# Moving the convolution-constant setup later in the first head, on the tensor, vector and scalar engines

A Trainium2 kernel in raw Bass, reviewed for correctness before it was run.

## The reference

~~~python
import math
import jax, jax.numpy as jnp
from jax import lax
import numpy as np
D_MODEL = 1024
BATCH = 1
SEQ = 512
DEPTH = 1
DEC_BATCH = 8
DEC_SEQ = 8
PAST_LEN = 4096
PAGE_SIZE = 128
HG_HEADS = 8
HG_DK = D_MODEL // HG_HEADS
HG_DV = HG_DK
HG_WIDTH = HG_HEADS * HG_DK
HG_CHUNK = 32
NSA_HEADS = 16
NSA_HD = D_MODEL // NSA_HEADS
NSA_KV_HEADS = 4
NSA_GROUP = NSA_HEADS // NSA_KV_HEADS
NSA_WIDTH = NSA_HEADS * NSA_HD
KV_WIDTH = NSA_KV_HEADS * NSA_HD
N_NSA_BRANCH = 3
CMP_BLOCK = 32
SEL_BLOCK = 64
SEL_TOPK = 8
WINDOW = 512
Q_BLOCK = 128
SEL_Q_BLOCK = 64
FORCE_BONUS = 1.0e4
ATT_SCALE = NSA_HD ** -0.5
N_BRANCH = 2
D_FF = 2816
CONV_W = 3
EPS = 1e-6
NEG = -1e30
IN_SPLITS = (HG_WIDTH,) * 4 + (NSA_WIDTH,) + (KV_WIDTH,) * 6 + (NSA_HEADS * N_NSA_BRANCH, N_BRANCH * D_MODEL)
IN_COLS = sum(IN_SPLITS)
IN_OFFSETS = [int(o) for o in np.cumsum(IN_SPLITS)[:-1]]
kernel_name = 'hybrid_hgrn2_nsa_convffn_step'
def rmsnorm(x, g):
    x32 = x.astype(jnp.float32)
    y = x32 * lax.rsqrt(jnp.mean(x32 * x32, axis=-1, keepdims=True) + EPS)
    return (y * g.astype(jnp.float32)).astype(x.dtype)
def masked_softmax(s, mask):
    s = jnp.where(mask, s.astype(jnp.float32), NEG)
    e = jnp.where(mask, jnp.exp(s - jnp.max(s, axis=-1, keepdims=True)), 0.0)
    return e / jnp.maximum(jnp.sum(e, axis=-1, keepdims=True), 1e-30)
def mixer_inputs(x, g_pre, w_in):
    h = rmsnorm(x, g_pre)
    return jnp.split(h @ w_in, IN_OFFSETS, axis=-1)
def stack_kv(k, v):
    B, T = k.shape[:2]
    return jnp.stack([k.reshape(B, T, NSA_KV_HEADS, NSA_HD), v.reshape(B, T, NSA_KV_HEADS, NSA_HD)], axis=2)
def hgrn2_scan(q, logf, k, v, s0):
    B, T, H, _ = q.shape
    C = math.gcd(T, HG_CHUNK)
    N = T // C
    f32 = jnp.float32
    rs = lambda a: a.astype(f32).reshape(B, N, C, H, a.shape[-1]).transpose(1, 0, 3, 2, 4)
    qc, gc, kc, vc = rs(q), rs(logf), rs(k), rs(v)
    b = jnp.cumsum(gc, axis=3)
    b_last = b[:, :, :, -1:, :]
    q_in = qc * jnp.exp(b)
    k_out = kc * jnp.exp(b_last - b)
    q_rel = qc * jnp.exp(b - b_last)
    causal = jnp.tril(jnp.ones((C, C), dtype=bool))
    attn = jnp.where(causal, jnp.einsum('nbhtk,nbhsk->nbhts', q_rel, k_out), 0.0)
    o_intra = jnp.einsum('nbhts,nbhsv->nbhtv', attn, vc)
    chunk_update = jnp.einsum('nbhsk,nbhsv->nbhkv', k_out, vc)
    decay = jnp.exp(b_last[:, :, :, 0, :])
    def step(S, inp):
        d, u = inp
        return d[..., None] * S + u, S
    s_final, s_prev = lax.scan(step, s0.astype(f32), (decay, chunk_update))
    o_inter = jnp.einsum('nbhtk,nbhkv->nbhtv', q_in, s_prev)
    o = (o_intra + o_inter).transpose(1, 0, 3, 2, 4).reshape(B, T, H, v.shape[-1])
    return o, s_final
def hgrn2_branch(hq, hf, hi, hg, lb, norm_g, s0):
    B, T = hq.shape[:2]
    f32 = jnp.float32
    heads = lambda a: a.reshape(B, T, HG_HEADS, -1)
    lbh = lb.reshape(HG_HEADS, HG_DK)
    z = heads(hf).astype(f32)
    logf = jnp.log(lbh + (1.0 - lbh) * jax.nn.sigmoid(z))
    k = (1.0 - lbh) * jax.nn.sigmoid(-z)
    o, s_new = hgrn2_scan(jax.nn.silu(heads(hq)), logf, k, heads(hi), s0)
    o = rmsnorm(o, norm_g) * jax.nn.silu(heads(hg).astype(f32))
    return o.reshape(B, T, HG_WIDTH).astype(hq.dtype), s_new
def gqa_attend(q, k, v, mask):
    s = jnp.einsum('bntgrd,bnsgd->bngrts', q, k) * ATT_SCALE
    p = masked_softmax(s, mask)
    return jnp.einsum('bngrts,bnsgd->bntgrd', p.astype(v.dtype), v), p
def block_means(rows):
    B, L = rows.shape[:2]
    nc = L // CMP_BLOCK
    blk = rows[:, :nc * CMP_BLOCK].astype(jnp.float32).reshape((B, nc, CMP_BLOCK) + rows.shape[2:])
    return blk.mean(axis=2).astype(rows.dtype)
def compressed_branch(qg, kc, q_pos):
    nc = kc.shape[1]
    blk_end = (jnp.arange(nc) + 1) * CMP_BLOCK - 1
    mask = blk_end[None, :] <= q_pos[:, None]
    o, p = gqa_attend(qg[:, None], kc[:, None, :, 0], kc[:, None, :, 1], mask)
    return o[:, 0], p[:, 0].sum(axis=2)
def select_blocks(imp, q_pos, n_sel):
    B, G, T, nc = imp.shape
    ratio = SEL_BLOCK // CMP_BLOCK
    imp = jnp.pad(imp, ((0, 0), (0, 0), (0, 0), (0, n_sel * ratio - nc))).reshape(B, G, T, n_sel, ratio).sum(-1)
    blk = jnp.arange(n_sel)[None, :]
    cur = (q_pos // SEL_BLOCK)[:, None]
    forced = (blk == 0) | (blk == cur)
    score = jnp.where(blk <= cur, imp + jnp.where(forced, FORCE_BONUS, 0.0), NEG)
    top, idx = lax.top_k(score, min(SEL_TOPK, n_sel))
    return idx, top > NEG / 2
def sel_attend(qg, kv, idx, valid, q_pos):
    B, G, T, K = idx.shape
    k = kv[..., 0, :].reshape(B, G, T, K * SEL_BLOCK, NSA_HD)
    v = kv[..., 1, :].reshape(B, G, T, K * SEL_BLOCK, NSA_HD)
    key_pos = (idx[..., None] * SEL_BLOCK + jnp.arange(SEL_BLOCK)).reshape(B, G, T, K * SEL_BLOCK)
    mask = jnp.repeat(valid, SEL_BLOCK, axis=-1) & (key_pos <= q_pos[:, None])
    s = jnp.einsum('btgrd,bgtsd->bgrts', qg, k) * ATT_SCALE
    p = masked_softmax(s, mask[:, :, None])
    return jnp.einsum('bgrts,bgtsd->btgrd', p.astype(v.dtype), v)
def window_prompt(qg, kvw):
    B, T = qg.shape[:2]
    qb = math.gcd(T, Q_BLOCK)
    nqb = T // qb
    span = WINDOW + qb
    kv_pad = jnp.pad(kvw, ((0, 0), (WINDOW, 0), (0, 0), (0, 0), (0, 0)))
    rows = jnp.arange(nqb)[:, None] * qb + jnp.arange(span)[None, :]
    kvb = kv_pad[:, rows]
    key_pos = rows - WINDOW
    q_pos = jnp.arange(T).reshape(nqb, qb)
    d = q_pos[:, :, None] - key_pos[:, None, :]
    mask = (key_pos[:, None, :] >= 0) & (d >= 0) & (d < WINDOW)
    o, _ = gqa_attend(qg.reshape(B, nqb, qb, NSA_KV_HEADS, NSA_GROUP, NSA_HD),
                      kvb[:, :, :, 0], kvb[:, :, :, 1], mask[None, :, None, None])
    return o.reshape(B, T, NSA_KV_HEADS, NSA_GROUP, NSA_HD)
def window_sample(qg, win_buf, kvw_new, q_pos):
    wb = win_buf.shape[1]
    kv = jnp.concatenate([win_buf.astype(kvw_new.dtype), kvw_new], axis=1)
    key_pos = PAST_LEN - wb + jnp.arange(kv.shape[1])
    d = q_pos[:, None] - key_pos[None, :]
    mask = (d >= 0) & (d < WINDOW)
    o, _ = gqa_attend(qg[:, None], kv[:, None, :, 0], kv[:, None, :, 1], mask)
    return o[:, 0], kv[:, -wb:]
def nsa_combine(o_c, o_s, o_w, ngate):
    B, T = o_c.shape[:2]
    g = jax.nn.sigmoid(ngate.astype(jnp.float32)).reshape(B, T, NSA_KV_HEADS, NSA_GROUP, N_NSA_BRANCH)
    o = g[..., 0:1] * o_c + g[..., 1:2] * o_s + g[..., 2:3] * o_w
    return o.reshape(B, T, NSA_WIDTH).astype(o_c.dtype)
def nsa_prompt(nq, kvc, kvs, kvw, ngate):
    B, T = nq.shape[:2]
    qg = nq.reshape(B, T, NSA_KV_HEADS, NSA_GROUP, NSA_HD)
    q_pos = jnp.arange(T)
    o_c, imp = compressed_branch(qg, block_means(kvc), q_pos)
    n_sel = -(-T // SEL_BLOCK)
    idx, valid = select_blocks(imp, q_pos, n_sel)
    k_top = idx.shape[-1]
    sel_blocks = jnp.pad(kvs, ((0, 0), (0, n_sel * SEL_BLOCK - T), (0, 0), (0, 0), (0, 0))).reshape(
        B, n_sel, SEL_BLOCK, 2, NSA_KV_HEADS, NSA_HD)
    b_idx = jnp.arange(B)[:, None, None, None]
    g_idx = jnp.arange(NSA_KV_HEADS)[None, :, None, None]
    qb = math.gcd(T, SEL_Q_BLOCK)
    nqb = T // qb
    def sweep(args):
        q_blk, idx_blk, valid_blk, pos_blk = args
        kv = sel_blocks[b_idx, idx_blk, :, :, g_idx, :]
        return sel_attend(q_blk, kv, idx_blk, valid_blk, pos_blk)
    o_s = lax.map(sweep, (qg.reshape(B, nqb, qb, NSA_KV_HEADS, NSA_GROUP, NSA_HD).swapaxes(0, 1),
                          idx.reshape(B, NSA_KV_HEADS, nqb, qb, k_top).transpose(2, 0, 1, 3, 4),
                          valid.reshape(B, NSA_KV_HEADS, nqb, qb, k_top).transpose(2, 0, 1, 3, 4),
                          q_pos.reshape(nqb, qb)))
    o_s = o_s.swapaxes(0, 1).reshape(B, T, NSA_KV_HEADS, NSA_GROUP, NSA_HD)
    o_w = window_prompt(qg, kvw)
    return nsa_combine(o_c, o_s, o_w, ngate)
def nsa_sample(nq, kvc, kvs, kvw, ngate, pool_c, pool_s, win_buf, page_table):
    B, T = nq.shape[:2]
    qg = nq.reshape(B, T, NSA_KV_HEADS, NSA_GROUP, NSA_HD)
    q_pos = PAST_LEN + jnp.arange(T)
    past_c = pool_c[page_table].reshape(B, PAST_LEN, 2, NSA_KV_HEADS, NSA_HD)
    kc = jnp.concatenate([block_means(past_c).astype(kvc.dtype), block_means(kvc)], axis=1)
    o_c, imp = compressed_branch(qg, kc, q_pos)
    n_sel = -(-(PAST_LEN + T) // SEL_BLOCK)
    idx, valid = select_blocks(imp, q_pos, n_sel)
    bpp = PAGE_SIZE // SEL_BLOCK
    n_past_blk = PAST_LEN // SEL_BLOCK
    pool_blk = pool_s.reshape(-1, SEL_BLOCK, 2, NSA_KV_HEADS, NSA_HD)
    b_idx = jnp.arange(B)[:, None, None, None]
    g_idx = jnp.arange(NSA_KV_HEADS)[None, :, None, None]
    pidx = jnp.minimum(idx, n_past_blk - 1)
    phys = page_table[b_idx, pidx // bpp] * bpp + pidx % bpp
    n_new_blk = -(-T // SEL_BLOCK)
    new_blk = jnp.pad(kvs, ((0, 0), (0, n_new_blk * SEL_BLOCK - T), (0, 0), (0, 0), (0, 0))).reshape(
        B, n_new_blk, SEL_BLOCK, 2, NSA_KV_HEADS, NSA_HD)
    nidx = jnp.clip(idx - n_past_blk, 0, n_new_blk - 1)
    kv_sel = jnp.where((idx < n_past_blk)[..., None, None, None],
                       pool_blk[phys, :, :, g_idx, :].astype(kvs.dtype),
                       new_blk[b_idx, nidx, :, :, g_idx, :])
    o_s = sel_attend(qg, kv_sel, idx, valid, q_pos)
    o_w, win_new = window_sample(qg, win_buf, kvw, q_pos)
    return nsa_combine(o_c, o_s, o_w, ngate), win_new
def merge_out(o_hg, o_nsa, mgate, w_out):
    B, T = o_hg.shape[:2]
    g = jax.nn.sigmoid(mgate.astype(jnp.float32)).reshape(B, T, N_BRANCH, D_MODEL)
    u = g[:, :, 0] * o_hg + g[:, :, 1] * o_nsa
    return u.astype(o_hg.dtype) @ w_out
def conv_ffn(h, w_up, conv_w, conv_b, w_down, buf):
    T = h.shape[1]
    up = h @ w_up
    ext = jnp.concatenate([buf.astype(up.dtype), up], axis=1)
    c = conv_b + ext[:, 0:T] * conv_w[0]
    for j in range(1, CONV_W):
        c = c + ext[:, j:j + T] * conv_w[j]
    a, b = jnp.split(c, 2, axis=-1)
    return (jax.nn.silu(a) * b) @ w_down, ext[:, T:]
def setup_inputs(seed: int = 0) -> dict:
    key = jax.random.key(seed)
    ks = jax.random.split(key, 24)
    f32 = jnp.float32
    n_pages = PAST_LEN // PAGE_SIZE
    n_used = DEC_BATCH * n_pages
    n_pool = (5 * n_used + 3) // 4
    wb = min(WINDOW, PAST_LEN)
    nrm = lambda k, shape, s: jax.random.normal(k, shape, f32) * s
    page_table = jax.random.permutation(ks[0], n_pool)[:n_used].reshape(DEC_BATCH, n_pages).astype(jnp.int32)
    return {
        'x_prompt': nrm(ks[1], (BATCH, SEQ, D_MODEL), 1.0),
        'x_sample': nrm(ks[2], (DEC_BATCH, DEC_SEQ, D_MODEL), 1.0),
        'cache_cmp_kv': nrm(ks[3], (DEPTH, n_pool, PAGE_SIZE, 2, NSA_KV_HEADS, NSA_HD), 1.0),
        'cache_sel_kv': nrm(ks[4], (DEPTH, n_pool, PAGE_SIZE, 2, NSA_KV_HEADS, NSA_HD), 1.0),
        'page_table': page_table,
        'state_win_kv': nrm(ks[5], (DEPTH, DEC_BATCH, wb, 2, NSA_KV_HEADS, NSA_HD), 1.0),
        'state_hgrn': nrm(ks[6], (DEPTH, DEC_BATCH, HG_HEADS, HG_DK, HG_DV), 0.5),
        'state_conv': nrm(ks[7], (DEPTH, DEC_BATCH, CONV_W - 1, 2 * D_FF), 1.0),
        'w_in': nrm(ks[8], (DEPTH, D_MODEL, IN_COLS), D_MODEL ** -0.5),
        'hg_lb_logits': nrm(ks[9], (DEPTH + 1, HG_WIDTH), 0.1),
        'hg_norm_g': 1.0 + nrm(ks[10], (DEPTH, HG_DV), 0.05),
        'w_out': nrm(ks[11], (DEPTH, D_MODEL, D_MODEL), D_MODEL ** -0.5),
        'w_up': nrm(ks[12], (DEPTH, D_MODEL, 2 * D_FF), D_MODEL ** -0.5),
        'conv_w': nrm(ks[13], (DEPTH, CONV_W, 2 * D_FF), 0.5),
        'conv_b': nrm(ks[14], (DEPTH, 2 * D_FF), 0.01),
        'w_down': nrm(ks[15], (DEPTH, D_FF, D_MODEL), D_FF ** -0.5),
        'g_pre_mix': 1.0 + nrm(ks[16], (DEPTH, D_MODEL), 0.05),
        'g_post_mix': 1.0 + nrm(ks[17], (DEPTH, D_MODEL), 0.05),
        'g_pre_ffn': 1.0 + nrm(ks[18], (DEPTH, D_MODEL), 0.05),
        'g_post_ffn': 1.0 + nrm(ks[19], (DEPTH, D_MODEL), 0.05),
    }
def reference(x_prompt, x_sample, cache_cmp_kv, cache_sel_kv, page_table, state_win_kv, state_hgrn, state_conv,
              w_in, hg_lb_logits, hg_norm_g, w_out, w_up, conv_w, conv_b, w_down,
              g_pre_mix, g_post_mix, g_pre_ffn, g_post_ffn):
    B, T = x_prompt.shape[:2]
    DB = x_sample.shape[0]
    lbs = jnp.cumsum(jax.nn.softmax(hg_lb_logits.astype(jnp.float32), axis=0), axis=0)
    xp, xs = x_prompt, x_sample
    cmp_p, cmp_s, sel_p, sel_s, win_p, win_s, hg_p, hg_s, cv_p, cv_s = ([] for _ in range(10))
    for l in range(DEPTH):
        hq, hf, hi, hg, nq, kc, vc, ksl, vsl, kw, vw, ng, mg = mixer_inputs(xp, g_pre_mix[l], w_in[l])
        o_hg, s_hg = hgrn2_branch(hq, hf, hi, hg, lbs[l], hg_norm_g[l],
                                  jnp.zeros((B, HG_HEADS, HG_DK, HG_DV), jnp.float32))
        kvc, kvs, kvw = stack_kv(kc, vc), stack_kv(ksl, vsl), stack_kv(kw, vw)
        o_nsa = nsa_prompt(nq, kvc, kvs, kvw, ng)
        xp = xp + rmsnorm(merge_out(o_hg, o_nsa, mg, w_out[l]), g_post_mix[l])
        f_out, cbuf = conv_ffn(rmsnorm(xp, g_pre_ffn[l]), w_up[l], conv_w[l], conv_b[l], w_down[l],
                               jnp.zeros((B, CONV_W - 1, 2 * D_FF), xp.dtype))
        xp = xp + rmsnorm(f_out, g_post_ffn[l])
        cmp_p.append(kvc)
        sel_p.append(kvs)
        win_p.append(kvw[:, -min(WINDOW, T):])
        hg_p.append(s_hg)
        cv_p.append(cbuf)
        hq, hf, hi, hg, nq, kc, vc, ksl, vsl, kw, vw, ng, mg = mixer_inputs(xs, g_pre_mix[l], w_in[l])
        o_hg, s_hg = hgrn2_branch(hq, hf, hi, hg, lbs[l], hg_norm_g[l], state_hgrn[l])
        kvc, kvs, kvw = stack_kv(kc, vc), stack_kv(ksl, vsl), stack_kv(kw, vw)
        o_nsa, wbuf = nsa_sample(nq, kvc, kvs, kvw, ng, cache_cmp_kv[l], cache_sel_kv[l], state_win_kv[l], page_table)
        xs = xs + rmsnorm(merge_out(o_hg, o_nsa, mg, w_out[l]), g_post_mix[l])
        f_out, cbuf = conv_ffn(rmsnorm(xs, g_pre_ffn[l]), w_up[l], conv_w[l], conv_b[l], w_down[l], state_conv[l])
        xs = xs + rmsnorm(f_out, g_post_ffn[l])
        cmp_s.append(kvc)
        sel_s.append(kvs)
        win_s.append(wbuf)
        hg_s.append(s_hg)
        cv_s.append(cbuf)
    return (xp, xs,
            jnp.stack(cmp_p), jnp.stack(cmp_s),
            jnp.stack(sel_p), jnp.stack(sel_s),
            jnp.stack(win_p), jnp.stack(win_s),
            jnp.stack(hg_p), jnp.stack(hg_s),
            jnp.stack(cv_p), jnp.stack(cv_s))
_drawn_inputs = setup_inputs
def setup_inputs(seed=0):
    import zlib
    import numpy as np
    out = dict(_drawn_inputs(seed))
    spreads = {}
    factors = {'conv_b': 6.082}
    for name, (base, spread) in spreads.items():
        noise = np.random.default_rng([zlib.crc32(name.encode()), seed]).standard_normal(out[name].shape)
        drawn = base * np.exp(spread * noise) if base else spread * noise
        out[name] = __import__('jax').numpy.asarray(drawn.astype(out[name].dtype))
    for name, factor in factors.items():
        out[name] = (out[name] * factor).astype(out[name].dtype)
    return out
~~~

## The kernel before

This version passed the check below.

Parts that the change does not touch are left out, as marked.

~~~python
import numpy as np
import concourse.bass as bass
from concourse import mybir
from contextlib import ExitStack
F32 = mybir.dt.float32
BF16 = mybir.dt.bfloat16
U32 = mybir.dt.uint32
I32 = mybir.dt.int32
ALU = mybir.AluOpType
ACT = mybir.ActivationFunctionType
AX = mybir.AxisListType
P = 128
D = 1024
T = 512
SB = 8
ST = 8
S = SB * ST
N = T + S
NHF = N // 2
KD = D // P
PT = T // P
TT = PT + 1
TR = [P] * PT + [S]
HH = 8
CH = 32
NCH = T // CH
CPT = P // CH
NH, G, R, HD = 16, 4, 4, 64
KV = G * HD
BR = 3
CB = 32
PB = T // CB
NPG = 32
SELB = 64
NSB = NPG * P // SELB
WIN = 512
FF = 2816
NF = FF // P
EPS = 1e-6
NEG = -1.0e30
BONUS = 1.0e4
SCALE = HD ** -0.5
WB = 256
O_HQ, O_HF, O_HI, O_HG, O_NQ, O_KV = 0, D, 2 * D, 3 * D, 4 * D, 5 * D
O_NG = O_KV + 6 * KV
O_MG = O_NG + NH * BR
C_KS, C_VS, C_KW, C_VW = 2 * KV, 3 * KV, 4 * KV, 5 * KV
NSLOT = 4
U_KV = 4 * HH
U_KT = U_KV + 15
U_CM = U_KT + 4
U_NG = U_CM + 1
U_NQ = U_NG + 1
U_MG = U_NQ + 8
U_UP = U_MG + 16
B_KV = 4 * HH
B_NG = B_KV + 6
B_NQ = B_NG + 1
B_MG = B_NQ + 4
B_WO = B_MG + 8
B_UP = B_WO + 4
B_DN = B_UP + NF
DN_T = [(0, 4), (4, 4), (8, 4), (12, 4), (16, 4), (20, 2)]
PGC = 4
NPC = NPG // PGC
NC = NPC + 2
LAG = NC + 4
K_POOL = (0, 1, 2)
KAHEAD, VAHEAD = 4, 4
NKR, NVR = 6, 5
# ... lines 71 to 73 left out
def build(nc, x_p, x_s, cache_c, cache_s, ptab, win_kv, st_hg, st_cv, w_in, lb_lg, hg_g, w_out, w_up,
# ... lines 75 to 77 left out
    with ctx:
        def sb(name, shape, dt=F32):
            return ctx.enter_context(nc.sbuf_tensor(name, shape, dt))
        def sem(name):
            return ctx.enter_context(nc.semaphore(name))
# ... lines 83 to 127 left out
        M = 48892
# ... lines 129 to 144 left out
        CROW = 4 * 2 * KV
# ... lines 146 to 186 left out
        SELW = NPG * P + S
        SCW = SELW + WIN + S
# ... lines 189 to 225 left out
        EXS = 2 + T
        EXT = EXS + SB * (ST + 2)
        ext = [[view(EXT) for _ in range(2)] for _ in range(2)]
        CVW = EXT - 2
# ... lines 230 to 232 left out
        NCO = 2 + 2 * SB
# ... lines 234 to 248 left out
        ps = ctx.enter_context(nc.psum_tensor("ps", [P, 8, 512], F32))
# ... lines 250 to 252 left out
        dconst = sem("dconst")
        rep_ok = sem("rep_ok")
        econst = sem("econst")
        actc = sem("actc")
# ... lines 257 to 378 left out
        gate_d = nc.dram_tensor("gate_scratch", (S, NH * BR), F32, kind="Internal").ap()
# ... lines 380 to 422 left out
        B_ALL = B_DN + 2 * len(DN_T)
# ... lines 424 to 453 left out
        NPR = T - NHF
# ... lines 455 to 464 left out
        TILES = ((3, 0), (2, 1))
        STEPS = [(i, gp, r, br) for ij in TILES for gp in range(2) for r in range(R) for i in ij for br in range(2)]
        GPART = ((0, 0, 2 * P), (S, 2 * P, N - 2 * P))
# ... lines 468 to 471 left out
        NU = len(STEPS)
        NQ = NU // PT
        TLAG, VLAG = 2, 3
        NP = 5
        PIECES = [[(2 * 512 * k, 1024)] for k in range(4)] + [[(NPG * P, S), (SELW, WIN + S)]]
# ... lines 477 to 486 left out
        NCST = 30
        WSEQ = [("wo", 0)] + [x for i in range(1, TT) for x in (("wo", i), ("tr", i - 1))] + [("tr", TT - 1)]
        @block.sync
        def _(sp):
# ... lines 491 to 540 left out
            K_SP = [j for j in range(PGC) if j not in K_POOL]
# ... lines 542 to 547 left out
            for s in range(NC * SB + LAG):
                b, c = divmod(s + KAHEAD, NC)
                if b < SB and c <= NPC:
                    kq = b * (NPC + 1) + c
                    if kq >= KAHEAD:
                        wait(sp, ek_ok, 2 * (kq - NKR + 1))
                        e_load(kq, 0, K_SP)
                b, c = divmod(s + VAHEAD - LAG, NC)
                if 0 <= b < SB and c <= NPC:
                    kq = b * (NPC + 1) + c
                    if kq >= NVR:
# ... lines 559 to 590 left out
        def _(pool):
# ... lines 592 to 641 left out
            for h in range(HH + 1):
# ... lines 643 to 645 left out
                if h > 0:
# ... lines 647 to 649 left out
                    if o == 0:
                        pool.wait_ge(rep_ok, 1)
                    for i in range(PT):
                        if o:
# ... lines 654 to 678 left out
            for m, (i, gp, r, br) in enumerate(STEPS):
# ... lines 680 to 682 left out
                g.tensor_scalar(v, v, ssm[:, m % 4, 1:2], gate[:, i, BR * h + 1 + br:BR * h + 2 + br], ALU.mult, ALU.mult)\
                    .then_inc(pn_ok[1], 1)
                if m % 2 and 16 < m < 16 + 2 * len(early) + 1:
                    e_gather(*early[(m - 16) // 2])
            pool.wait_ge(pv_ok, NU)
            pool.wait_ge(qbd_ok, 4)
            for s in range(NC * SB + LAG):
                b, c = divmod(s + KAHEAD, NC)
                if b < SB and c < NPC:
                    kq = b * (NPC + 1) + c
                    if kq >= KAHEAD:
# ... lines 694 to 726 left out
            sums_w(1)
            for j in range(NF):
                pool.wait_ge(up_a, 2 * j + 2)
                pool.wait_ge(up_v, 5 * j + 5)
                wait(pool, cot_ok, j - 1)
                for a in range(2):
                    e, o = ext[j % 2][a], cog[j % 2][:, a * NCO:(a + 1) * NCO]
                    g.tensor_copy(o[:, 0:2], e[:, T:T + 2])
                    ins = g.tensor_copy(o[:, 2:NCO].rearrange("p (b w) -> p b w", w=2),
                                        e[:, EXS:EXT].rearrange("p (b t) -> p b t", t=ST + 2)[:, :, ST:ST + 2])
                ins.then_inc(cog_ok, 1)
                if j + 1 < NF:
                    last_w(j + 1)
                if j + 2 < NF:
                    pool.wait_ge(cnv_ok, j + 1)
                    sums_w(j + 2)
        @block.scalar
        def _(act):
            a = nc.scalar
            n_a = [0]
            def mark(ins):
                ins.then_inc(a_dn, 1)
                n_a[0] += 1
            def link(ins):
                mark(ins)
                act.wait_ge(a_dn, n_a[0])
            a.preload_act_table_set("natural_log_exp_and_others")
            for q in range(4):
                act.dma_start(pti[q:P:4, :], ptab.rearrange("b j -> j b"), allow_slow_non_contiguous=True).then_inc(pt_in, 16)
            def factor(rows, ss, rs):
                link(a.activation(rs, ss, ACT.Ln, scale=1.0 / D, bias=epsc[0:rows]))
                a.activation(rs, rs, ACT.Exp, scale=-0.5).then_inc(rs_ok, 1)
            act.wait_ge(const, 1)
            for i in range(TT):
                n = TR[i]
                act.wait_ge(x_in[i], 16)
                link(a.activation(junk[0:n, :], xt[i][0:n, :], ACT.Square, accum_out=st_ss[0:n, 0, i:i + 1]))
                factor(n, st_ss[0:n, 0, i:i + 1], st_rs[0:n, 0, i:i + 1])
            act.wait_ge(const, NCST)
            act.wait_ge(dconst, 1)
            a.activation(lbt[:, 1:3, :], lbt[:, 1:3, :], ACT.Exp).then_inc(actc, 1)
            def unit(u):
                act.wait_ge(proj, u + 1)
            def h_sig(h, k, buf):
                u = 4 * h + k
                unit(u)
                if k == 0:
                    wait(act, ohg_ok, h - 1)
                a.activation(halves(buf[h % 2]), pu(u), ACT.Sigmoid).then_inc(eq_ok, 1)
            def h_ef(h):
                u = 4 * h + 1
                unit(u)
                a.activation(halves(rb[h % 2]), pu(u), ACT.Sigmoid)
                a.activation(halves(eb[h % 2]), pu(u), ACT.Sigmoid, scale=-1.0).then_inc(ef_ok, 1)
            def h_lf(h):
                a.preload_act_table_set("natural_log_exp_and_others")
                act.wait_ge(ef_ok, h + 1)
                a.activation(fb[h % 2], rb[h % 2], ACT.Ln, scale=oml[:, h:h + 1], bias=lb[:, h:h + 1]).then_inc(lf_ok, 1)
            def h_v(h):
                u = 4 * h + 2
                unit(u)
                b0 = 2 * (u % 2)
                a.activation(vt[h % 2][:, 0:PT, :], ps[:, b0, :].rearrange("p (i c) -> p i c", c=P), ACT.Copy)
                a.activation(vt[h % 2][0:S, PT, :], ps[0:S, b0 + 1, 0:P], ACT.Copy).then_inc(vt_ok, 1)
            def h_exps(h):
                act.wait_ge(d_ok, h + 1)
                x, f, r = xb[h % 2], fb[h % 2], rb[h % 2]
                link(a.activation(x, f, ACT.Exp))
                a.activation(f, f, ACT.Exp, scale=-1.0)
                a.activation(r, r, ACT.Exp).then_inc(ex_ok, 1)
            def h_ktok(h):
                act.wait_ge(ktr_ok, h + 1)
                a.activation(ktok, ps[:, 4, :].rearrange("p (i t) -> p i t", t=P), ACT.Copy)
                act.wait_ge(at_ok, h + 1)
                a.activation(ktok_s[0:S, :], ps[0:S, 6, 0:P], ACT.Copy).then_inc(ktok_ok, 1)
            def h_norm(h):
                on = ktok
                act.wait_ge(o_ok, h + 1)
                rows = [(TR[i], ps[0:TR[i], 7, i * P:(i + 1) * P] if i < PT else ps[0:S, 6, 2 * P:3 * P],
                         on[:, i, :] if i < PT else ktok_s[0:S, :]) for i in range(TT)]
                for i, (n, o, x) in enumerate(rows):
                    mark(a.activation(x, o, ACT.Square, accum_out=oss[0:n, 0, i:i + 1]))
                act.wait_ge(a_dn, n_a[0])
                parts = [oss[:, :, 0:PT], oss[0:S, :, PT:TT]]
                for q, n in zip(parts, (P, S)):
                    mark(a.activation(q[:, 1, :], q[:, 0, :], ACT.Ln, scale=1.0 / P, bias=epsc[0:n]))
                act.wait_ge(a_dn, n_a[0])
                for q in parts:
                    mark(a.activation(q[:, 1, :], q[:, 1, :], ACT.Exp, scale=-0.5))
                act.wait_ge(a_dn, n_a[0])
                for i, (n, o, x) in enumerate(rows):
                    ins = a.activation(x, o, ACT.Copy, scale=oss[0:n, 1, i:i + 1])
                ins.then_inc(hn_ok, 1)
            def kv_rows(u):
                p, k = divmod(u - U_KV, 5)
                unit(u)
                if k < 4:
                    c0, i = (2 * p + k // 2) * KV, 2 * (k % 2)
                    ins = a.activation(kvt[:, i:i + 2, c0:c0 + KV], ps[:, 2 * (u % 2):2 * (u % 2) + 2, 0:KV], ACT.Copy)
                else:
                    for e in range(2):
                        c0 = (2 * p + e) * KV
                        ins = a.activation(kvt[0:S, PT, c0:c0 + KV], ps[64 * e:64 * e + S, 2 * (u % 2), 0:KV], ACT.Copy)
                ins.then_inc(kv_ok, 1)
            for h in range(HH + 1):
                new, old = h < HH, h > 0
                if old:
                    h_sig(h - 1, 3, gb)
                if new:
                    h_sig(h, 0, qb)
                else:
                    act.wait_ge(cg_used, SB * 7)
                    kv_rows(U_KV)
                if old:
                    h_ktok(h - 1)
# ... lines 842 to 879 left out
            for n in range(NU + TLAG):
# ... lines 881 to 889 left out
                if m >= 0:
# ... lines 891 to 895 left out
                    a.activation(pT[m % 2][0][:, 0:i + 1, :], ps[:, 4, 0:(i + 1) * P].rearrange("p (j t) -> p j t", t=P),
                                 ACT.Copy).then_inc(pT_ok[0], 1)
                if n % NQ == NQ - 3 and n < NU - 3:
                    c_exp(n // NQ + 1)
            def e_c2(b):
# ... lines 901 to 923 left out
            for s in range(NC * SB + LAG):
                b, c = divmod(s, NC)
                if b < SB and c <= NPC:
                    kq = b * (NPC + 1) + c
                    if kq >= 3:
# ... lines 929 to 958 left out
                if s == 1:
                    e_c7(0)
                if 1 <= c < 5 and 0 < b <= SB:
                    e_exp(b - 1, [c - 1] if c < 4 else [3, 4])
            for q in range(KD - 1):
# ... lines 964 to 1051 left out
        def _(dve):
# ... lines 1053 to 1112 left out
            v.tensor_tensor(cm2, cmask[:, 0:2], cmask[:, 2:4], ALU.add)
            v.tensor_tensor(cms2[0:S], cmask_s[:, 0:4], cmask_s[:, 4:8], ALU.add).then_inc(rep_ok, 1)
            for z in zq:
                mark(v.memset(z, 0.0))
            mark(v.memset(att, 0.0))
            mark(v.memset(att_s, 0.0))
            def conv_consts():
                dve.wait_ge(econst, 2)
                mark(v.tensor_copy(cpar[:, :, :], ps[:, 5, 0:8 * NF].rearrange("p (a c) -> p a c", a=4)))
# ... lines 1122 to 1153 left out
            def silu(h, k, buf, count):
                u = 4 * h + k
                b = buf[h % 2]
                dve.wait_ge(eq_ok, count)
                v.tensor_tensor(halves(b), pu(u), halves(b), ALU.mult).then_inc(qg_ok, 1)
            def kq(h):
                q, e, r, f, x = qb[h % 2], eb[h % 2], rb[h % 2], fb[h % 2], xb[h % 2]
                dve.wait_ge(ex_ok, h + 1)
                dve.wait_ge(qg_ok, 2 * h + 1)
                for (o, m, t, k, n) in ((0, T, CH, 0, NCH), (T, S, ST, NCH, SB)):
                    mark(v.tensor_copy(dec[h % 2][:, k:k + n], r[:, o:o + m].rearrange("p (c t) -> p c t", t=t)[:, :, t - 1]))
                dve.wait_ge(v_dn, n_v[0])
                v.scalar_tensor_tensor(e, e, oml[:, h:h + 1], f, ALU.mult, ALU.mult)
                v.tensor_tensor(x, x, q, ALU.mult)
                v.tensor_tensor(zq[h % 2][:, :, 3 * ST:4 * ST], r[:, T:N].rearrange("p (b t) -> p b t", t=ST),
                                q[:, T:N].rearrange("p (b t) -> p b t", t=ST), ALU.mult)
                v.tensor_tensor(r[:, 0:T], r[:, 0:T], q[:, 0:T], ALU.mult).then_inc(kq_ok, 1)
            def masked(h):
                dve.wait_ge(at_ok, h + 1)
                v.copy_predicated(att, hmask[:, :].bitcast(U32).unsqueeze(1).to_broadcast([P, PT, P]),
                                  ps[:, 5, :].rearrange("p (i t) -> p i t", t=P))
                dve.wait_ge(ktok_ok, h + 1)
                v.copy_predicated(att_s[0:S, :], hmask_s[:, :].bitcast(U32), ps[0:S, 6, 128:128 + S]).then_inc(att_ok, 1)
            def states(h):
                d = dec[h % 2]
                wait(dve, state_out, 32 * h)
                for q in range(2):
                    dve.wait_ge(u_ok, 6 * h + 2 * q + 2)
                    for k in range(8 * q, 8 * q + 8):
                        c = k % CPT
                        o = 2 * P * (k // CPT % 2) + P * (c % 2)
                        up = ps[:, 4 + c // 2, o:o + P]
                        if k == 0:
                            ins = v.tensor_copy(st[:, 1, :], up)
                        else:
                            ins = v.scalar_tensor_tensor(st[:, k + 1, :], st[:, k, :], d[:, k:k + 1], up, ALU.mult, ALU.add)
                        if k % 8 < 7:
                            link(ins)
                    ins.then_inc(st_ok, 1)
                    dve.wait_ge(st_ok, 3 * h + q + 1)
                dve.wait_ge(s0_in[h % 2], 16 * (h // 2 + 1))
                dve.wait_ge(u_ok, 6 * h + 6)
                for b in range(SB):
                    ins = v.scalar_tensor_tensor(s1s[:, b, :], s0s[h % 2][:, b, :], d[:, NCH + b:NCH + b + 1],
                                                 ps[:, 4 + b // 4, (b % 4) * P:(b % 4 + 1) * P], ALU.mult, ALU.add)
                ins.then_inc(st_ok, 1)
            def head_out(h):
                w = gb[h % 2]
                dve.wait_ge(hnt_ok, h + 1)
                dve.wait_ge(qg_ok, 2 * h + 2)
                v.scalar_tensor_tensor(ohg[:, h, 0:T], ps[:, 7, :], par[:, 32:33], w[:, 0:T], ALU.mult, ALU.mult)
                v.scalar_tensor_tensor(ohg[:, h, T:N], ps[:, 6, 192:192 + S], par[:, 32:33], w[:, T:N], ALU.mult, ALU.mult)\
                    .then_inc(ohg_ok, 1)
            for h in range(HH + 1):
                new, old = h < HH, h > 0
                if new:
                    silu(h, 0, qb, 2 * h + 1)
                if h == 0:
                    conv_consts()
                if old:
                    masked(h - 1)
                if new:
                    rowsum(2)
                if old:
                    states(h - 1)
                if new:
                    prep2(h)
                    rowsum(2)
                    kq(h)
                    rowsum(1)
                if old:
                    head_out(h - 1)
                if new:
                    rowsum(1)
                    silu(h, 3, gb, 2 * h + 2)
                    rowsum(1)
            dve.wait_ge(ohg_ok, HH)
            dve.wait_ge(state_out, 32 * HH)
            mark(v.memset(kcz, 0.0))
            link(v.memset(vcz, 0.0))
            dve.wait_ge(proj, U_CM + 1)
            b0 = 2 * (U_CM % 2)
            for e in range(2):
                v.tensor_copy(kcz[64 * e:64 * e + 64, :, e, :], ps[64 * e:64 * e + 64, b0, 0:2 * PB].rearrange("p (g c) -> p g c", g=2))
            for r in range(R):
                ins = v.tensor_copy(vcz[CB * r:CB * r + CB, :, r, :], ps[CB * r:CB * r + CB, b0 + 1, 0:KV].rearrange("p (g d) -> p g d", g=G))
            ins.then_inc(cm_ok, 1)
            link(v.memset(qbd, 0.0))
            mark(v.memset(pcm, 0.0))
            dve.wait_ge(gt_ok, 1)
            v.tensor_copy(gate[0:S, PT, :], ps[0:S, 6, PT * NH * BR:TT * NH * BR])
            for x in range(2):
                ins = v.tensor_copy(gate[:, 2 * x:2 * x + 2, :],
                                    ps[:, 5 + x, 2 * x * NH * BR:(2 * x + 2) * NH * BR].rearrange("p (i c) -> p i c", c=NH * BR))
            ins.then_inc(ge_ok, 1)
            def sample_queries(gp, e):
                dve.wait_ge(nq_ok, 8)
                for r in range(R):
                    src = nqT[64 * e:64 * e + 64, 4 * gp + r, T:N].rearrange("p (b t) -> p b t", t=ST)
                    o = e * R * ST + r * ST
                    ins = v.tensor_copy(qbd[64 * e:64 * e + 64, :, gp, o:o + ST], src)
                ins.then_inc(qbd_ok, 1)
            gv = gate[:, :, :].rearrange("p i (h r) -> p i h r", r=BR)
            def c_scores(q):
                wait(dve, cpr_ok, q)
                dve.wait_ge(csc_ok, q + 1)
                for ii, i in enumerate(chain_parts(q)[0]):
                    mark(v.tensor_tensor(pcw[:, 8 * ii:8 * ii + 8, :].rearrange("p (e r) c -> p e r c", e=2),
                                         ps[:, 7, ii * P:(ii + 1) * P].rearrange("p (r e c) -> p e r c", r=R, e=2),
                                         cpen[:, i:i + 1, :].unsqueeze(1).to_broadcast([P, 2, R, PB]), ALU.add))
                dve.wait_ge(v_dn, n_v[0])
                link(v.tensor_reduce(cst1[:, 0, :], pcw, AX.X, ALU.max))
                v.tensor_tensor(pcw, pcw, cst1[:, 0, :].unsqueeze(2).to_broadcast([P, NH, PB]), ALU.subtract).then_inc(cms_ok, 1)
            def c_probs(q):
                tiles, gp = chain_parts(q)
                dve.wait_ge(cex_ok, q + 1)
                for ii, i in enumerate(tiles):
                    x = pcw[:, 8 * ii:8 * ii + 8, :]
                    mark(v.tensor_tensor(x, x, cm01[:, i:i + 1, :].to_broadcast([P, 8, PB]), ALU.mult))
                dve.wait_ge(v_dn, n_v[0])
                link(v.tensor_reduce(cst1[:, 1, :], pcw, AX.X, ALU.add))
                link(v.tensor_scalar(cst1[:, 1, :], cst1[:, 1, :], 1e-30, None, ALU.max))
                link(v.reciprocal(cst1[:, 1, :], cst1[:, 1, :]))
                for ii, i in enumerate(tiles):
                    mark(v.tensor_tensor(cst1[:, 2, 8 * ii:8 * ii + 8], cst1[:, 1, 8 * ii:8 * ii + 8], gv[:, i, 8 * gp:8 * gp + 8, 0], ALU.mult))
                dve.wait_ge(v_dn, n_v[0])
                wait(dve, cpt_ok, q)
# ... lines 1281 to 1291 left out
            for n in range(NU + VLAG + 1):
                m = n - VLAG - 1
                if m >= 0 and m % 2:
                    heads_out(m)
                if n < NU:
# ... lines 1297 to 1309 left out
                if 0 <= m < NU:
# ... lines 1311 to 1313 left out
                    v.tensor_copy(pT[m % 2][1][:, 0:i + 1, :], ps[:, 5, 0:(i + 1) * P].rearrange("p (j t) -> p j t", t=P)).then_inc(pT_ok[1], 1)
                if n % NQ == NQ - 4 and n < NU - 4:
                    c_scores(n // NQ + 1)
                if n % NQ == NQ - 2 and n < NU - 2:
                    c_probs(n // NQ + 1)
                if n in (6, 10, 22, 26):
# ... lines 1320 to 1369 left out
            for s in range(NC * SB + LAG + 1):
                b, c = divmod(s, NC)
                w = sc[b % 2]
                m = s - LAG - 1
                if m >= 0 and m % NC == NC - 1:
                    e_out(m // NC)
                if s == NC * SB + 8:
# ... lines 1377 to 1385 left out
                if b < SB:
                    if c == 0 and b:
                        e_c10(b)
                    x = est[:, b % 2, :]
# ... lines 1390 to 1403 left out
                    else:
# ... lines 1405 to 1410 left out
                        v.tensor_reduce(x[:, 13:14], x[:, 10:12], AX.X, ALU.max, negate=True).then_inc(enm_ok, 1)
                if c == 5 and 0 < b <= SB:
                    y = est[:, (b - 1) % 2, :]
                    dve.wait_ge(eexp_ok, NP * b)
# ... lines 1415 to 1418 left out
                d = int(b == 0)
                if c == 2 + d and b < SB:
                    e_cmp(b)
                if b + 1 < SB:
# ... lines 1423 to 1432 left out
            def merged(q, x):
# ... lines 1434 to 1443 left out
                else:
                    if q == KD // 2 and x == 1:
                        dve.wait_ge(ons_ok, 1)
                        dve.wait_ge(u_hT, KD)
# ... lines 1448 to 1561 left out
        def _(pe):
# ... lines 1563 to 1608 left out
            def head_unit(h, k):
# ... lines 1610 to 1615 left out
                for i in range(TT):
                    n = TR[i]
                    if i == 2 and h > 0:
                        h_updates(h - 1, 1)
                    for j in range(KD):
# ... lines 1621 to 1625 left out
            t.transpose(ps[:, 4, 0:33], prow[:, :], ident[0:33, 0:33]).then_inc(econst, 1)
            def conv_consts():
                pe.wait_ge(cw_in, 32)
                for k in range(4):
                    mm = t.transpose(ps[:, 5, 2 * NF * k:2 * NF * (k + 1)], crow[0:2 * NF, k, :], ident[0:2 * NF, 0:2 * NF])
                mm.then_inc(econst, 1)
                pe.wait_ge(rep_ok, 1)
                t.matmul(ps[:, 6, 0:2 * ST], rep8[:, :], c16[:, :, :], start=True, stop=True).then_inc(econst, 1)
            def transposes(i, pairn, src):
# ... lines 1635 to 1643 left out
            def first_unit():
# ... lines 1645 to 1647 left out
                for a in range(2):
                    for k in range(KD):
                        if a == 0 and k == KD // 2:
                            pe.wait_ge(xn_ok, TT)
                            transposes(PT, 3, xn[PT % 2])
# ... lines 1653 to 1681 left out
                pe.wait_ge(vm_ok, 5 * h + 5)
                pe.wait_ge(st_ok, 3 * h + 2)
                for r in range(2):
                    t.matmul(ps[:, 4 + r, :], ktok_s[32 * r:32 * r + 32, :], vms[32 * r:32 * r + 32].rearrange("p b v -> p (b v)"),
                             start=True, stop=True).then_inc(u_ok, 1)
            def h_out(h):
                r = rb[h % 2]
                vv = vt[h % 2]
                pe.wait_ge(vt_ok, h + 1)
                for i in range(PT):
                    pe.wait_ge(st_ok, 3 * h + i // 2 + 1)
                    t.matmul(ps[:, 7, i * P:(i + 1) * P], att[:, i, :], vv[:, i, :], start=True, stop=False, skip_group_check=True)
                    for c in range(CPT):
                        k = i * CPT + c
                        if k:
                            t.matmul(ps[CH * c:CH * c + CH, 7, i * P:(i + 1) * P], r[:, k * CH:(k + 1) * CH], st[:, k, :],
                                     start=False, stop=True, skip_group_check=True)
                t.matmul(ps[0:S, 6, 2 * P:3 * P], att_s[0:S, :], vv[0:S, PT, :], start=True, stop=False, skip_group_check=True)
                pe.wait_ge(s0_in[h % 2], 16 * (h // 2 + 1))
                for x in range(4):
                    for q in range(2):
                        b = 4 * q + x
                        mm = t.matmul(ps[32 * q:32 * q + 32, 6, 2 * P:3 * P], zq[h % 2][:, b, (3 - x) * ST:(7 - x) * ST],
                                      s0s[h % 2][:, b, :], start=False, stop=(x == 3), skip_group_check=True)
                mm.then_inc(o_ok, 1)
            def h_turn(h):
                pe.wait_ge(hn_ok, h + 1)
                for i in range(PT):
                    t.transpose(ps[:, 7, i * P:(i + 1) * P], ktok[:, i, :], ident[:, :])
                t.transpose(ps[:, 6, 192:192 + S], ktok_s[0:S, :], ident[0:S, 0:S]).then_inc(hnt_ok, 1)
            def kv_unit(u):
                p, k = divmod(u - U_KV, 5)
                if k < 4:
                    b = B_KV + 2 * p + k // 2
                    if k % 2 == 0:
                        weights(b)
                    rows(u, k % 2, b)
                    return
                banks_free(u)
                w = [wslot[(B_KV + 2 * p + e) % NSLOT].rearrange("p (k c) -> p k c", c=WB) for e in range(2)]
                for j in range(KD):
                    for e in range(2):
                        mm = t.matmul(ps[64 * e:64 * e + S, 2 * (u % 2), 0:WB], hT[:, j, T:N], w[e][:, j, :],
                                      start=(j == 0), stop=(j == KD - 1))
                mm.then_inc(proj, 1)
            def h_first(h):
                h_updates(h, 0)
            def h_rest(h):
                if h == HH - 1:
                    h_updates(h, 1)
                h_updates_s(h)
                h_out(h)
            STAGES = (h_keys, h_first, h_rest, h_turn)
            for h in range(HH + 1):
                for k in range(4):
                    if h == 0 and k == 0:
                        first_unit()
                        conv_consts()
                    elif h < HH:
                        head_unit(h, k)
                    else:
                        kv_unit(U_KV + k)
                    if h > 0:
                        STAGES[k](h - 1)
            for u in range(U_KV + 4, U_KT):
                kv_unit(u)
            pe.wait_ge(kv_ok, U_KT - U_KV)
            for u in range(U_KT, U_CM):
                br, gp = divmod(u - U_KT, 2)
                c0 = (C_KS, C_KW)[br] + gp * P
                banks_free(u)
                for i in range(TT):
                    n = TR[i]
                    mm = t.transpose(ps[:, 2 * (u % 2) + i // PT, (i % PT) * P:(i % PT) * P + n], kvt[0:n, i, c0:c0 + P], ident[0:n, 0:n])
                mm.then_inc(proj, 1)
            banks_free(U_CM)
            b0 = 2 * (U_CM % 2)
            for gp in range(2):
                for i in range(PT):
                    t.matmul(ps[:, b0, gp * PB + i * CPT:gp * PB + (i + 1) * CPT], kvt[:, i, gp * P:(gp + 1) * P], amean[:, :],
                             start=True, stop=True)
            for i in range(PT):
                mm = t.matmul(ps[:, b0 + 1, 0:KV], avm[:, i, :, :].rearrange("p r c -> p (r c)"), kvt[:, i, KV:2 * KV],
                              start=(i == 0), stop=(i == PT - 1))
            mm.then_inc(proj, 1)
            banks_free(U_NG)
            weights(B_NG)
            w = wslot[B_NG % NSLOT][:, 0:KD * NH * BR].rearrange("p (k c) -> p k c", c=NH * BR)
            for k in range(KD):
                for p0, o, n in GPART:
                    mm = t.matmul(ps[p0:p0 + NH * BR, 2 * (U_NG % 2), 0:n], w[:, k, :], hT[:, k, o:o + n], start=(k == 0), stop=(k == KD - 1))
            mm.then_inc(proj, 1)
            def nq_unit(j, ahead=None):
                b, u = B_NQ + j // 2, U_NQ + j
                if j % 2 == 0:
                    weights(b)
                lhs = wcol(b, j % 2)
                banks_free(u)
                for a in range(2):
                    if a and ahead:
                        ahead()
                    for k in range(KD):
                        mm = t.matmul(ps[:, 2 * (u % 2) + a, 0:NHF], lhs(k), hT[:, k, a * NHF:(a + 1) * NHF],
                                      start=(k == 0), stop=(k == KD - 1))
                mm.then_inc(proj, 1)
            def gate_tokens():
                pe.wait_ge(gs_ok, 1)
                for i in range(TT):
                    x = int(i >= 2)
                    p0, o, _ = GPART[x]
                    src = gsig[p0:p0 + NH * BR, i * P - o:i * P - o + TR[i]]
                    mm = t.transpose(ps[0:TR[i], 5 + x, i * NH * BR:(i + 1) * NH * BR], src, ident[p0:p0 + NH * BR, p0:p0 + NH * BR])
                mm.then_inc(gt_ok, 1)
            def c_scores(q):
                tiles, gp = chain_parts(q)
                if q:
                    pe.wait_ge(cpT_ok, q)
                for ii, i in enumerate(tiles):
                    for r in range(R):
                        j = ii * R + r
# ... lines 1802 to 1809 left out
            def values(m):
# ... lines 1811 to 1821 left out
                for j in range(i + 1):
                    for e, g, out in outs:
                        c0 = (C_VS, C_VW)[br] + g * HD
                        mm = t.matmul(out, kvt[:, j, c0:c0 + HD], pT[m % 2][e][:, j, :], start=False,
                                      stop=(br == 1 and j == i), skip_group_check=True)
                mm.then_inc(pv_ok, 1)
            def masked_scores(n):
# ... lines 1829 to 1854 left out
            for n in range(NU + VLAG):
# ... lines 1856 to 1868 left out
                if n >= VLAG:
                    values(n - VLAG)
                if n % NQ == NQ - 4 and n < NU - 4:
                    c_scores(n // NQ + 1)
            def e_c1(b):
# ... lines 1874 to 1896 left out
            def e_values(m):
# ... lines 1898 to 1914 left out
                for j, gp, br, values in parts:
                    mm = t.matmul(out[gp * S:(gp + 1) * S, br * P:(br + 1) * P], pTs[m % 2][0:rows_in, j, gp * S:(gp + 1) * S], values,
                                  start=False, stop=(cc == NC - 1 and j == 1), skip_group_check=True)
                mm.then_inc(epv_ok, 1)
            def scores(n):
# ... lines 1920 to 1946 left out
            for s in range(NC * SB + LAG):
                b, c = divmod(s, NC)
                m = s - LAG
                bb, cc = divmod(m, NC)
                keys = b < SB and c <= NPC
                kq = b * (NPC + 1) + c
                if keys:
# ... lines 1954 to 1980 left out
                if s < 3:
                    (e_c3, e_c7, e_c9)[s](0)
                if b < SB and c == 2 + d:
                    e_cv(b)
                if b < SB and b and c == 0:
                    e_c9(b)
                if b + 1 < SB:
# ... lines 1988 to 2001 left out
            def product(bank, lhs, rhs, first, count):
                for k in range(KD // 2):
                    mm = t.matmul(ps[:, bank, 0:NHF], lhs[:, k, :], rhs[:, k, :], start=(first and k == 0),
                                  stop=(k == KD // 2 - 1), skip_group_check=True)
                mm.then_inc(count, 1)
# ... lines 2007 to 2041 left out
            for idx, (what, i) in enumerate(WSEQ):
# ... lines 2043 to 2058 left out
                for a, k in steps:
                    if i == 0 and a == 0 and k in (0, 7, 6):
                        pe.wait_ge(u_hT, 2 * KD - (2 if k == 0 else k - 6))
                    ws = wslot[(B_WO + k // 2) % NSLOT].rearrange("p (k c) -> p k c", c=D)
# ... lines 2063 to 2103 left out
            for h in range(2):
                if h == 1:
                    pe.wait_ge(cvo_ok, NF)
                for q, (k0, nk) in enumerate(DN_T):
# ... lines 2108 to 2110 left out
                    steps = [(k, i) for k in range(k0, k0 + nk) for i in range(TT)]
                    if h == 1 and q == len(DN_T) - 1:
                        steps.sort(key=lambda x: x[1])
                    for k, i in steps:
                        if h == 0 and i == 0:
                            pe.wait_ge(g_ok, k + 1)
                        n = TR[i]
                        bank = (TT * h + i) % 8
                        if k == 0 and TT * h + i >= 8:
                            pe.wait_ge(fo_ok, TT * h + i - 8 + 1)
                        if i < PT:
# ... lines 2122 to 2130 left out
_INS = ['x_prompt', 'x_sample', 'cache_cmp_kv', 'cache_sel_kv', 'page_table', 'state_win_kv', 'state_hgrn', 'state_conv',
        'w_in', 'hg_lb_logits', 'hg_norm_g', 'w_out', 'w_up', 'conv_w', 'conv_b', 'w_down',
        'g_pre_mix', 'g_post_mix', 'g_pre_ffn', 'g_post_ffn']
_OUTS = [(1, T, D), (SB, ST, D), (1, 1, T, 2, G, HD), (1, SB, ST, 2, G, HD), (1, 1, T, 2, G, HD), (1, SB, ST, 2, G, HD),
         (1, 1, WIN, 2, G, HD), (1, SB, WIN, 2, G, HD), (1, 1, HH, P, P), (1, SB, HH, P, P), (1, 1, 2, 2 * FF), (1, SB, 2, 2 * FF)]
def kernel(**inputs):
# ... lines 2137 to 2140 left out
    for name in _INS:
        a = np.ascontiguousarray(inputs[name])
        arrays[f"in_{name}"] = a
        args.append(nc.dram_tensor(f"in_{name}", a.shape, mybir.dt.from_np(a.dtype), kind="ExternalInput").ap())
    for i, shape in enumerate(_OUTS):
        args.append(nc.dram_tensor(f"out_{i}", shape, F32, kind="ExternalOutput").ap())
# ... lines 2147 to 2150 left out
~~~

## The change

The convolution parameters and a small replicated table are needed long after the first HGRN head, yet their PE transposes and DVE copies sit between unit 0 and unit 1 and ahead of the first head's chain. The change issues the PE part after the second projection unit and the DVE part after `kq(0)`, so the forget-gate projection and the first key/query preparation start sooner. PE no longer waits on `rep_ok` before unit 1. ScalarE therefore takes its own `rep_ok` wait before the first `Ln`, which reads `oml` and `lb`.

~~~diff
--- before.py
+++ after.py
@@ -780,8 +780,10 @@
                 a.activation(halves(eb[h % 2]), pu(u), ACT.Sigmoid, scale=-1.0).then_inc(ef_ok, 1)
             def h_lf(h):
                 a.preload_act_table_set("natural_log_exp_and_others")
                 act.wait_ge(ef_ok, h + 1)
+                if h == 0:
+                    act.wait_ge(rep_ok, 1)
                 a.activation(fb[h % 2], rb[h % 2], ACT.Ln, scale=oml[:, h:h + 1], bias=lb[:, h:h + 1]).then_inc(lf_ok, 1)
             def h_v(h):
                 u = 4 * h + 2
                 unit(u)
@@ -1207,10 +1209,8 @@
             for h in range(HH + 1):
                 new, old = h < HH, h > 0
                 if new:
                     silu(h, 0, qb, 2 * h + 1)
-                if h == 0:
-                    conv_consts()
                 if old:
                     masked(h - 1)
                 if new:
                     rowsum(2)
@@ -1219,8 +1219,10 @@
                 if new:
                     prep2(h)
                     rowsum(2)
                     kq(h)
+                    if h == 0:
+                        conv_consts()
                     rowsum(1)
                 if old:
                     head_out(h - 1)
                 if new:
@@ -1735,13 +1737,14 @@
             for h in range(HH + 1):
                 for k in range(4):
                     if h == 0 and k == 0:
                         first_unit()
-                        conv_consts()
                     elif h < HH:
                         head_unit(h, k)
                     else:
                         kv_unit(U_KV + k)
+                    if h == 0 and k == 1:
+                        conv_consts()
                     if h > 0:
                         STAGES[k](h - 1)
             for u in range(U_KV + 4, U_KT):
                 kv_unit(u)
~~~

## The check

The check is the build for the chip, then a run in the instruction-level simulator with its race detector on. The run must end, and the outputs must be finite and agree with the reference within bounds. The ways it can end:

A. it passes
B. a data race: two accesses to the same memory (SBUF, PSUM or DRAM) that nothing orders, a PSUM bank conflict among them
C. a semaphore race: a wait that different increments can meet, or an increment or clear that is not ordered with a wait and can change what the wait sees
D. deadlock or hang: instructions wait on each other for ever, whether the build finds the cycle, the simulator stops, or the run times out
E. NaN or inf turns up in an output or on the way
F. wrong values: finite, but they differ from the reference by more than the check allows
G. a read of memory that was never written or still holds another tile's data, or an access out of bounds
H. the build refuses the kernel: no space, an operand or instruction that the hardware rules do not allow, or a check of the builder such as low-precision accumulation
I. the chip stops the program with an error

## The review, before the run

**PSUM banks 5 and 6: DVE's constant reads against PE's first key stage (least trust).**
- PE's `conv_consts` writes `ps[:, 5, 0:176]` (8·NF = 176) and `ps[:, 6, 0:16]`. DVE reads bank 5 in `v.tensor_copy(cpar[:, :, :], ps[:, 5, 0:8 * NF]...)`; the copy out of bank 6 must be in the omitted lines.
- The next PE writer of both banks is `h_keys(0)`. `masked(0)` reads its scores from `ps[:, 5, :]` and `ps[0:S, 6, 128:192]`, and `h_ktok` reads `ps[0:S, 6, 0:P]`.
- Before: DVE ran `silu(0,0)`, `conv_consts`, `rowsum`, `prep2(0)`, `rowsum`, `kq(0)`. The `kq_ok` increment that `h_keys(0)` must wait for (it consumes `e` and `x`) followed the constant reads, so one wait covered data and bank reuse.
- After: DVE runs `kq(0)`, then `conv_consts`. `kq_ok = 1` now says nothing about the bank 5 and 6 reads.

**Search for another edge into `h_keys(0)`.**
- On PE it follows `head_unit(1, 0)`, which is unit 4. Unit 4 reuses banks 0 and 1, so `banks_free(4)` should wait for unit 2's consumer, `h_v(0)` on ACT. That needs nothing from DVE after `kq(0)`.
- DVE's next visible PE-facing signal after the constants is `qg_ok = 2` from `silu(0, 3)`. PE needs it for unit 5, issued after `h_keys(0)`.
- In steady state `h_keys(h)` also needs `head_out(h-1)` to leave bank 6. That points to an `ohg_ok >= h` wait, which is empty at h = 0.
- `econst` runs PE to DVE, and `rep_ok` was raised long before.
- Unless the omitted body of `h_keys` holds a further wait, PE may overwrite bank 5 while `cpar` is being copied. The first two 128-column score tiles cover all 176 columns.
- Even disjoint columns would not help: the Trainium skill, "PSUM — Partial Sum Buffer", makes the same bank and quadrant the unit of collision between engines.

**ACT reads of `lb` and `oml`.** The old chain was `rep_ok` → PE → `proj` 2 → ACT. The new `act.wait_ge(rep_ok, 1)` restores it before the first `Ln`; later heads follow in ACT order. `h_ef(0)` runs before that wait but reads only PSUM. Its writes to `rb[0]` and `eb[0]` lose the old order too, which matters only if they share bytes with start-up scratch.

**PE source `crow`.** It is now read after `proj` reaches 2. This matters if a buffer written by `h_ef(0)` shares its bytes; the allocation is not visible.

**Deadlock.** DVE raises `rep_ok` before its head loop, so PE's wait after unit 1 can be met. DVE's `econst` wait needs PE only through unit 1 and the constants. `kq(0)` needs `ex_ok = 1`, reached through units 1 and 2, DVE's `prep2(0)` and ACT. No cycle found.

**Counts.** `econst` still goes 1 (the `prow` transpose), 2, 3. `rep_ok` is raised once and all its waits are `>= 1`. `n_v` is advanced as the DVE code is traced, so moving a `mark` keeps `v_dn` consistent. `rowsum` still totals 7 per head, matching `SB * 7`.

**Earlier uses of banks 5 and 6.** The second half of `first_unit` consumes the sample columns of `hT`, so its transposes have been evacuated before the constants are written. Safe.

**Late use of the constants.** `cpar` feeds the convolution far later. Shapes, dtypes and arithmetic are unchanged, so a quiet numeric error is unlikely to be reported before the race.

Chances: A 22%, B 66%, C 2%, D 3%, E 1%, F 3%, G 2%, H 1%, I 0%.

Forecast: B.

## The result

The version failed with a data race.

~~~text
PsumBankConflict: PSUM bank conflict (core 0): PE WRITE(ps) and the earlier DVE READ(ps) both use PSUM bank 6, partitions 0-31, and nothing orders them: the earlier instruction is DVE instruction #70 and engine PE is only synchronized with DVE instructions through #68. Two engines may not access one 2048-byte PSUM bank within the same 32-partition quadrant at the same time, reads included and whether or not their bytes overlap (here partitions 0-127 on DVE and 0-63 on PE): the bank is one single-ported RAM per partition and the hardware does not arbitrate. On trn2 the NEFF runs to completion and NRT reports TRAINIUM_NC_ERROR_TYPE_PSUM_COLLISION (NRT_EXEC_COMPLETED_WITH_ERR, code 1004), a colliding read can return corrupted data and a colliding Activation or DVE write is mostly dropped; measured for every pairing of a PE write, an Activation read or write and a DVE read or write in one block, clean across quadrants and across banks. Order the two with a semaphore wait, or put them on different banks. (neuron-cc's scheduler fences such pairs, in a pass concourse does not run; Tile serializes the accesses to each PSUM bank.)
Prior Instruction I-7315 : DVE TensorCopy wait:S[econst]>=3 out=[dt.float32@pen8_set:[[16, 128], [1, 16]]] in=[dt.float32@ps_set+3072:[[4096, 128], [1, 16]]]  update:S[v_dn]++1
Current Instruction I-10862 :  PE Matmult out=[dt.float32@ps_set+3072:[[4096, 64], [1, 128]]] in=[dt.float32@ident_set:[[128, 128], [1, 128]], dt.float32@mem_set+32512:[[48892, 128], [1, 64]]] start_tensor_calc=True stop_tensor_calc=True is_transpose=True tile_size=(128, 64) tile_position=(0, 0)  update:S[ktr_ok]++1
~~~

## The repair

A later version passed the same check. Against the failing version:

~~~diff
--- before.py
+++ after.py
@@ -1213,21 +1213,21 @@
                 if old:
                     masked(h - 1)
                 if new:
                     rowsum(2)
                 if old:
                     states(h - 1)
                 if new:
                     prep2(h)
                     rowsum(2)
-                    kq(h)
                     if h == 0:
                         conv_consts()
+                    kq(h)
                     rowsum(1)
                 if old:
                     head_out(h - 1)
                 if new:
                     rowsum(1)
                     silu(h, 3, gb, 2 * h + 2)
                     rowsum(1)
             dve.wait_ge(ohg_ok, HH)
             dve.wait_ge(state_out, 32 * HH)
~~~

## Why

**The fault.** The move takes `conv_consts()` on DVE from before `kq(h)` to after it:

`kq(h)` / `if h == 0:` / `conv_consts()`

`kq` ends in `v.tensor_tensor(r[:, 0:T], ...).then_inc(kq_ok, 1)`. The key stage on PE consumes what `kq` makes, so `kq_ok` is the natural signal for it. Before the change that signal also stood after both constant copies in DVE's program order. It therefore carried a second, unwritten promise: banks 5 and 6 are free. After the change it is raised while both copies are still to come.

**How the message comes about.**
- PE issues `conv_consts` after unit 1. Its matmul `t.matmul(ps[:, 6, 0:2 * ST], rep8[:, :], c16[:, :, :], ...)` puts 16 columns into bank 6 and raises `econst` to 3.
- DVE instruction #70 is the copy out of those columns. It waits for `econst>=3`, writes `pen8_set`, reads offset 3072 = 6 · 512 on 128 partitions by 16 columns, and updates only `v_dn`, which no line shown on PE waits for.
- PE then goes through units 2, 3 and 4 and enters `STAGES[0](0)`, which is `h_keys(0)`. The reported instruction is a transpose to 64 partitions by 128 columns at offset 3072 that raises `ktr_ok`. That matches the sample-key block which `h_ktok` reads as `ps[0:S, 6, 0:P]`.
- PE is synchronized with DVE only through #68. If the `cpar` copy is #69, then #68 is the last instruction of `kq(0)`, the one that raises `kq_ok`. The numbers fit, but the bodies of `h_keys` and of the rest of `conv_consts` are left out, so this is an inference.

The footprints share more than a bank. DVE reads columns 0–15 and PE writes columns 0–127, so on partitions 0–63 the bytes overlap as well.

**The repair.** It swaps two calls, so that `conv_consts()` stands before `kq(h)` again, though still after `prep2(h)` and the second `rowsum(2)`. The `cpar` copy is traced through `mark`, and #70 updates `v_dn` too. Inside `kq`, `dve.wait_ge(v_dn, n_v[0])` therefore counts them, and they are complete before the instruction that raises `kq_ok`. Any wait by PE on `kq_ok` now covers the bank reads. This is a cure: it restores a real order and hides nothing from the checker.

The repair leaves the other two parts of the change in place, and the version passes. PE's `conv_consts` after unit 1 and ScalarE's `act.wait_ge(rep_ok, 1)` thus do not cause the race by themselves.

**Not settled.** The `cpar` read of bank 5 also lies after `kq_ok`, so the score writes into bank 5 look exposed in the same way. The run stopped at bank 6, and a wait in the omitted lines could separate them. Whether ScalarE's `rep_ok` wait is needed is not shown either.

## On a chip

Yes, it can do harm: by the Trainium skill's "PSUM — Partial Sum Buffer", a PE write and a VectorE read in one bank and quadrant are not arbitrated, the run ends with status 1004, and a colliding read mostly returns wrong data. Here the columns overlap too, so a transpose that lands before the copy would put key data into `pen8` even without a same-cycle collision. Whether the two meet in time on a chip is not shown.

## The review in hindsight

The review was right. The deciding step was to ask what else the old position of `conv_consts` had guaranteed: "`kq_ok = 1` now says nothing about the bank 5 and 6 reads." It then looked for a replacement edge through unit 4's bank reuse, `qg_ok`, `ohg_ok`, `econst` and `rep_ok`, and found none that orders the reads before `h_keys(0)`.

One small flaw is the emphasis. The worked collision was "PE may overwrite bank 5 while `cpar` is being copied", while the tool reported bank 6. Printed code pointed there: `h_ktok` waits for `ktr_ok` before it reads bank 4, and for `at_ok` before `ps[0:S, 6, 0:P]`. The sample keys therefore pass through bank 6 at columns 0–127, over the 16 constant columns. The review had quoted that read but did not set the column ranges side by side. The 22% left for a pass rested on the omitted body of `h_keys`.

## What to carry to other kernels

When work is moved past an instruction that raises a semaphore, list everything that semaphore was ordering, not only the data it is named for. A "data ready" signal often also tells another engine that earlier PSUM reads are finished. For each PSUM bank the moved code touches, find the next engine to use that bank and quadrant, and name the wait that now orders the two. Placing the moved read before the increment that the next user already waits for can cost no new semaphore; check that the read is also complete by then.
